# A change to a kernel

A Trainium2 kernel in Tile. Each change is traced through the code before it is run; then its result is given, and at the end why.

## The inputs

From the reference program:

~~~python
D_MODEL = 1024
BATCH = 1
SEQ = 2048
DEPTH = 1
RET_HEADS = 4
RET_DK = 64
RET_DV = 128
RET_CHUNK = 128
RET_ROPE_BASE = 10000.0
SWA_HEADS = 8
SWA_KV_HEADS = 2
SWA_HEAD_DIM = 64
SWA_GROUP = SWA_HEADS // SWA_KV_HEADS
WINDOW = 128
SWA_BLOCK = WINDOW
NUM_BUCKETS = 32
MAX_DISTANCE = 128
RET_QK = RET_HEADS * RET_DK
RET_V = RET_HEADS * RET_DV
SWA_Q = SWA_HEADS * SWA_HEAD_DIM
SWA_KV = SWA_KV_HEADS * SWA_HEAD_DIM
D_MIX = RET_V + SWA_Q
SPLIT_SIZES = (RET_QK, RET_QK, RET_V, RET_V, SWA_Q, SWA_KV, SWA_KV, SWA_Q)
D_IN = sum(SPLIT_SIZES)
NORM_EPS = 1e-6
GN_EPS = 1e-5
NEG_INF = -1e30
kernel_name = "hybrid_retention_swa_sink_layer"
_drawn_inputs = setup_inputs
def setup_inputs(seed: int = 0) -> dict:
    key = jax.random.key(seed)
    ks = jax.random.split(key, 9)
    f32 = jnp.float32
    x = jax.random.normal(ks[0], (BATCH, SEQ, D_MODEL), f32)
    norm_w = 1.0 + 0.02 * jax.random.normal(ks[1], (D_MODEL,), f32)
    w_in = jax.random.normal(ks[2], (D_MODEL, D_IN), f32) * D_MODEL ** -0.5
    ret_norm_w = 1.0 + 0.02 * jax.random.normal(ks[3], (RET_V,), f32)
    q_norm_w = 1.0 + 0.02 * jax.random.normal(ks[4], (SWA_HEAD_DIM,), f32)
    k_norm_w = 1.0 + 0.02 * jax.random.normal(ks[5], (SWA_HEAD_DIM,), f32)
    sinks = 0.5 * jax.random.normal(ks[6], (SWA_HEADS,), f32)
    rel_bias = 0.1 * jax.random.normal(ks[7], (NUM_BUCKETS, SWA_HEADS), f32)
    w_out = jax.random.normal(ks[8], (D_MIX, D_MODEL), f32) * D_MIX ** -0.5
    return {"x": x, "norm_w": norm_w, "w_in": w_in, "ret_norm_w": ret_norm_w,
            "q_norm_w": q_norm_w, "k_norm_w": k_norm_w, "sinks": sinks,
            "rel_bias": rel_bias, "w_out": w_out}
def setup_inputs(seed=0):
    import zlib
    import numpy as np
    out = dict(_drawn_inputs(seed))
    spreads = {}
    factors = {'norm_w': 3.249,
     'ret_norm_w': 7.665,
     'q_norm_w': 8.0,
     'k_norm_w': 8.0,
     'sinks': 8.0,
     'rel_bias': 8.0}
    for name, (base, spread) in spreads.items():
        noise = np.random.default_rng([zlib.crc32(name.encode()), seed]).standard_normal(out[name].shape)
        drawn = base * np.exp(spread * noise) if base else spread * noise
        out[name] = __import__('jax').numpy.asarray(drawn.astype(out[name].dtype))
    for name, factor in factors.items():
        out[name] = (out[name] * factor).astype(out[name].dtype)
    return out
~~~

## The kernel

This version passes the check below. Parts that the changes do not touch are left out, as marked.

~~~python
import bisect
import itertools
import numpy as np
import concourse.bass as bass
import concourse.tile as tile
from concourse import mybir
from concourse._compat import with_exitstack
from concourse.masks import make_identity
F32 = mybir.dt.float32
F32R = mybir.dt.float32r
I32 = mybir.dt.int32
U16 = mybir.dt.uint16
AF = mybir.ActivationFunctionType
ALU = mybir.AluOpType
PSUM = bass.MemoryType.PSUM
DRAM = bass.MemoryType.DRAM
S, D = 2048, 1024
P = 128
NCH = S // P
NP = NCH // 2
HALF = P // 2
KT = D // P
RH, RDK, RDV = 4, 64, 128
AH, KVH, HD = 8, 2, 64
GRP = AH // KVH
NEG = -1e30
NORM_EPS = 1e-6
GN_EPS = 1e-5
RSQRT_MAGIC = 1597463007.0
FIRST_PAIRS = 2
NORMED = 4
BASED = 4
SUMMED = 4
CAP = {"k": 90, "lg": 4, "pT": 2, "vn": 1, "bank": 8}
WIDE = {"k": 512, "lg": 640, "pT": 1280, "vn": 1152}
SMALL, COUNTS = 3, {"ms": 1, "rxt": 1, "rqk0t": 1, "rqk1t": 1, "state": 4, "sT": 2}
SHARE = {"x": 11, "raw": 92, "acc": 58, "wr": 28, "wh": 19, "att": 17, "ret": 35, "rin": 87, "gate": 25, "mix": 53, "norm": 14, "res": 7, "turned": 18, "vn": 3, "first": 5, "block": 3, "rest": 6}
AHEAD_OF = {"x": 5.0, "wh": 8.0}
AHEAD, SPARE, SPARED = 14.5, 5, ("raw", "wr")
STEPS = ((1, 2), (6,), (5,), (7, 4), (3,))
class Turns:
    def __init__(self, many):
        groups = [range(p, min(p + many, NP)) for p in range(0, NP, many)]
        self.all = [(m, p) for step in STEPS for group in groups for m in step for p in group]
        self.at = {mp: i for i, mp in enumerate(self.all)}
        self.first = {m: min(self.at[m, p] for p in range(NP)) for m in range(1, 8)}
FOURS, THREES, TWOS = Turns(4), Turns(3), Turns(2)
OPENING = 4
SEM = 0.06
WARM = 4
BACKLOG = 1.5
LATE = 0.7
CUTS = {"quarters": 1, "eighths": 2, "columns": 3, "bands": 4}
ENDS = {}
CHANGE, LESSER = 0.2, 0.13
PIECE, FIRST, ASKED, LONG, MORE = 256, 193, 320, 5.5, 1.0125
LATER, CROWD, MOST, SOONER = 2.0, 0.25, 2, 22.0
SETTLED, INSIDE = 0.8, 0.3
def change(a, b):
    return 0.0 if a == b else LESSER if 0 < a < 3 and 0 < b < 3 else CHANGE
class Buf:
    def __init__(self, tag=None, shape=None, dtype=F32, name="", share=None, ap=None):
        self.tag, self.shape, self.dtype, self.name, self.share = tag, shape, dtype, name, share
        self.ap, self.left, self.end, self.slot = ap, 0, 0.0, None
        self.writer, self.readers = None, []
    def __call__(self):
        return self.ap
class Part(Buf):
    def __init__(self, whole, of):
        super().__init__()
        self.whole, self.of = whole, of
    def __call__(self):
        return self.of(self.whole())
class Op:
    __slots__ = ("cost", "go", "bufs", "new", "due", "after", "left", "ready", "n", "end", "seen", "set", "label", "by", "many")
class Program:
    def __init__(self, alloc, engines):
        self.ops, self.alloc, self.engines = [], alloc, engines
    def op(self, cost, go, r=(), w=(), due=0.0, table=None, label="", also=(), many=0):
        o = Op()
        o.cost, o.go, o.due, o.after, o.set, o.label, o.many = cost, go, due + SHIFT.get(label, 0.0), [], table, label, many * MORE
        o.n, o.left, o.ready, o.end, o.seen, o.by = len(self.ops), 0, 0.0, 0.0, 0.0, None
        deps = set()
        for b in r:
            if b.writer is not None:
                deps.add(b.writer)
        for b in w:
            if b.writer is not None:
                deps.add(b.writer)
            deps.update(b.readers)
        for b in r:
            b.readers.append(o)
        for b in w:
            b.writer, b.readers = o, []
        o.bufs = list(dict.fromkeys((*r, *w, *also)))
        for b in o.bufs:
            b.left += 1
        o.new = [b for b in (*w, *also) if b.ap is None and b.tag]
        for d in deps:
            if d is not o:
                d.after.append(o)
                o.left += 1
        self.ops.append(o)
        return o
    def emit(self):
        engines = self.engines
        avail = {e: [] for e in engines}
        free = dict.fromkeys(engines, 0.0)
        port, table, bus, cut = 0.0, None, 0.0, 0
        cap = dict(CAP)
        slots = {t: [(0.0, i) for i in range(n)] for t, n in cap.items()}
        used = dict.fromkeys(SHARE, 0)
        count = len(self.ops)
        place, border, asked = 0.0, FIRST, {}
        def late(o, s, occ):
            b, wait = border, 0.0
            while b <= place + o.many:
                a = b - ASKED
                at = s + (a - place) / o.many * occ if a >= place else asked.get(b, -LONG)
                wait = max(wait, at + LONG - s - (b - place) / o.many * occ)
                b += PIECE
            return wait
        def offer(o):
            for e in o.cost:
                bisect.insort(avail[e], (o.due, o.n, o))
# ... lines 126 to 128 left out
        done, now = 0, 0.0
        while done < count:
            best = None
            for e, found in avail.items():
# ... lines 133 to 136 left out
                for due, n, o in found[:48]:
# ... lines 138 to 183 left out
                    if top is None or s < top[0] - 1e-9 or (s < top[0] + 1e-9 and due < top[1]):
                        top = (s, due, n, o, wait, room)
                if top is not None and (best is None or top[:3] < best[0][:3]):
                    best = top, e
            if best is None:
                self.stuck(avail, used, slots)
            (s, _, _, o, wait, room), e = best
            occ, lat, shared = o.cost[e]
# ... lines 192 to 195 left out
            for b in o.new:
                if b.ap is None:
                    b.slot = slots[b.tag].pop(0)[1]
                    if b.share:
                        used[b.share] += 1
                    b.ap = self.alloc(b)
            if e == "Q":
                occ, lat, more = o.cost[e]
                bus = max(bus, s) + occ
                free[e] = max(s + more, bus - BACKLOG)
                o.end = bus + lat
            else:
                if wait:
                    s = s - 2.0 + wait
                if e == "A" and o.set:
                    table = o.set
                free[e] = s + occ
                o.end = s + lat
                if shared:
                    port = s + occ
                if e == "T":
                    s = max(free_before, o.ready, room) if o.set else s
                    s += change(cut, CUTS.get(o.set, 0))
                    cut = ENDS.get(o.set, CUTS.get(o.set, 0))
                    s += late(o, s, occ)
                    while border <= place + o.many:
                        border += PIECE
                    a = border - ASKED
                    while a <= place + o.many:
                        asked[a + ASKED] = s + max(a - place, 0) / max(o.many, 1) * occ if a >= place else asked.get(a + ASKED, s)
                        a += PIECE
                    place += o.many
                    free[e] = s + occ
                    o.end = s + lat
            o.seen = free[e]
            if e == "T" and o.set is None:
                now = max(now, o.due)
            o.go(engines[e])
            done += 1
            if LOG is not None:
                LOG.append((e, s, free[e], o))
            for b in o.bufs:
                b.left -= 1
                b.end = max(b.end, o.end)
                if not b.left and b.tag:
                    bisect.insort(slots[b.tag], (b.end + SEM, b.slot))
                    if b.share:
                        used[b.share] -= 1
            for d in o.after:
                d.left -= 1
                same = len(d.cost) == 1 and e in d.cost and e in ("T", "A", "Q") and not o.label.startswith("load")
                t = o.seen if same and e != "Q" else o.end + SEM
                if e == "Q" and now > 0:
                    t += LATE
                if t > d.ready:
                    d.ready, d.by = t, o
                if not d.left:
                    offer(d)
        self.time = max(free.values())
    def stuck(self, avail, used, slots):
        lines = [f"no operation can go: {used} { {t: len(f) for t, f in slots.items()} }"]
        for e, found in avail.items():
            for due, _, o in found[:4]:
                lines.append(f"{e} {due:.1f} {o.label} needs {[(b.name, b.share) for b in o.new if b.ap is None]}")
        raise RuntimeError("\n".join(lines))
LOG = None
SHIFT = {"store ": -1, "square qk": -0.25, "step": -0.5, "normalise": 0.5, "lo x": -0.5, "add res": 0.5, "hi w": -0.25, "turn by dma": 0.5}
TURN = (1.9635, 2.7, 1.35)
HELD = {"sums": ((3, 1), (3, 7), (5, 2), (5, 3), (5, 4), (5, 5), (6, 4), (6, 6), (6, 7)), "ro": (2, 4, 8, 9, 10, 15), "q": (1, 3, 7, 9, 13), "gates": (5,), "so": (8, 9, 12, 14, 15)}
TURNED = {"q": range(NCH), "qk": range(NCH), "gated": (0, 1, 6, 8, 15)}
EARLIER_Q, EARLIER_K = 3.0, 3.5
SCALED = (-7.0, 3.9)
def dve(n, two=False, lat=0.08):
    return (0.067 + n / 960, 0.067 + n / 960 + lat, two)
def act(n, more=0.0):
    return (0.094 + n / 1200 + more, 0.2 + n / 1200 + more, False)
def pool(n, two=True):
    return (0.05 + n * (2.34e-3 if two else 1.08e-3), 0.13 + n * (2.34e-3 if two else 1.08e-3), True)
def both(n):
    return {"V": dve(n, True)}
def small(n=1):
    return {"V": (0.09 * n, 0.17 * n, True)}
def f32r(n, count):
    t = count * (n / 2400 + 0.0135)
    return {"T": (t, t + 0.2, False)}
def f32(n, count):
    t = count * (n / 600 + 0.01)
    return {"T": (t, t + 0.25, False)}
def turns(count):
    t = 0.104 * count - 0.062
    return {"T": (t, t + 0.25, False)}
def dma(kb, issue=0.45):
    return {"Q": (0.0315 + kb / 320.95, 2.6, issue)}
VALUES = {"T": (2.46, 2.66, False)}
class Order:
    def __init__(self, tc):
        self.tc, self.last = tc, None
    def put(self, ins):
        if self.last is not None:
            self.tc.add_manual_dep(
                ins.ins,
                self.last.ins.name,
                mybir.DependencyInfo(mybir.DependencyClass.NoSync, mybir.DependencyReason.DATA),
                reason="order of the program",
            )
        self.last = ins
        return ins
class Engine:
    def __init__(self, order, engine):
        self.order, self.engine = order, engine
    def __getattr__(self, name):
        op = getattr(self.engine, name)
        return lambda *a, **k: self.order.put(op(*a, **k))
@with_exitstack
def layer(ctx, tc, xt, xfirst, xtok, nw, w_in, w_rn, qkw, sinks, biasg, rope, decays, dmask, gpow, w_out, out):
    nc = tc.nc
    order = Order(tc)
    V, G, A, Q, T = (Engine(order, e) for e in (nc.vector, nc.gpsimd, nc.scalar, nc.sync, nc.tensor))
    const = ctx.enter_context(tc.tile_pool(name="const", bufs=1))
    sbuf = ctx.enter_context(tc.tile_pool(name="pool", bufs=1))
    little = ctx.enter_context(tc.tile_pool(name="small", bufs=1))
    psum = ctx.enter_context(tc.tile_pool(name="psum", bufs=1, space=PSUM))
    dram = ctx.enter_context(tc.tile_pool(name="dram", bufs=1, space=DRAM))
    def alloc(b):
        tag = f"{b.tag}{b.slot}"
        if b.tag == "bank":
            return psum.tile([P, 512], F32, tag=tag, name=b.name)
        if b.tag in WIDE:
            return sbuf.tile([P, WIDE[b.tag]], b.dtype, tag=tag, name=b.name)
        return little.tile(b.shape, F32, tag=tag, name=b.name)
    prog = Program(alloc, {"V": V, "G": G, "A": A, "Q": Q, "T": T})
    op = prog.op
    def kb(name, share, dtype=F32):
        return Buf("k", None, dtype, name, share)
    def hb(name):
        return sb(name, [P, 256])
    def wide(name, share=None):
        return Buf(name, None, F32, name, share)
    def sb(name, shape):
        return Buf(name, shape, F32, name)
    def ps(share="rest", name="m"):
        return Buf("bank", None, F32, name, share)
    def fixed(shape, name, dtype=F32):
        return Buf(name=name, ap=const.tile(shape, dtype, name=name))
    def scratch(shape, name, n, dtype=F32):
        t = dram.tile([n, *shape], dtype, name=name)
        return [Buf(name=name, ap=t[i]) for i in range(n)]
    def given(ap):
        return Buf(ap=ap)
    BESIDE = {"A": (0.4, 3.5, False)}
    def load(b, src, due, kbytes=256, to=lambda t: t, cost=None, also=(), of=lambda t: t):
        op(
            cost or dma(kbytes), lambda e: e.dma_start(to(b()), of(src())), [src], [b], due, label=f"load {b.name}",
            also=also,
        )
    def store(dst, b, due, kbytes=256, of=lambda t: t):
        op(dma(kbytes), lambda e: e.dma_start(dst(), of(b())), [b], [dst], due, label=f"store {b.name}")
    def turn_by_dma(t, to, planes, due, of=None, also=()):
        apart = kb("apart", "turned")
        op(
            {"A": act(1024, 0.12)},
            lambda e: e.activation(
                apart().bitcast(U16).rearrange("p (h c) -> p h c", h=2),
                t().bitcast(U16).rearrange("p (c h) -> p h c", h=2), AF.Copy,
            ),
# ... lines 361 to 371 left out
    def f(t):
        return t.bitcast(F32)
# ... lines 374 to 394 left out
    akv_rows = dram.tile([(NCH + 1) * P, 512], F32, name="aq1_dram")
# ... lines 396 to 402 left out
    def rsqrt(eng, y, x, n, due, yb, xb, tag, cost=None):
# ... lines 404 to 428 left out
    def split(raw, n, due, share, name, scale=None):
# ... lines 430 to 455 left out
    def combine(a, b, alu, n, due, place=None, share=None, name="", scale=None):
# ... lines 457 to 472 left out
    def weights(src, c0, n, scale, base, seq):
        W = {m: [None] * 4 for m in range(1, 8)}
        at = {m: base + seq.first[m] for m in W}
        col, cols = scale
        def raw(q, i, due):
            t = kb("w", "wr")
            k, c = 4 * (q // 2) + i, c0 + q % 2 * n
            load(
                t, given(src[k * P : (k + 1) * P, c : c + n]), due - 3, n // 2, lambda t: t[:, :n],
            )
            return t
        def by(k):
            return (col, k) if k < cols else None
        def part(m, i, t, scale=None):
            W[m][i] = split(t, n, at[m] - 1.5 + 0.1 * i, "wh", "w", scale)
# ... lines 488 to 518 left out
        return W
    def blocks(src, base, seq, keep):
        B, held = {}, {}
        for m, p in seq.all:
            due = base + seq.at[m, p]
            if m in (1, 2):
                late = keep and m == 1 and p < OPENING
                held[m, p] = src(p, m - 1, base + seq.first[6] - 8 + 1.4 * p if late else due - 3)
                if late:
                    continue
            elif m == 6:
                soon = base + seq.first[6] - 4 + 1.4 * p
                a11, a21, a22 = held[1, p], src(p, 2, soon - 4), src(p, 3, soon - 4)
                s1 = held[5, p] = combine(a21, a22, ALU.add, 512, soon, None, "raw", "x")
# ... lines 533 to 536 left out
                if keep:
                    for i, k in enumerate((5, 6, 7, 3)):
                        if (k, p) in HELD["sums"]:
                            sums[k, p] = held[k, p]
                        else:
                            store(keep[i][p], held[k, p], base + seq.at[k, p] + 1)
            B[m, p] = split(held[m, p], 512, due - 0.6, "x", "x")
        return B
    sums = {}
    def kept_blocks(base, seq):
        B = {}
        of = {
            1: lambda p: x_in(2 * p, 0), 2: lambda p: x_in(2 * p, 1), 4: lambda p: x_in(2 * p + 1, 1),
            5: lambda p: s_dram[0][p], 6: lambda p: s_dram[1][p], 7: lambda p: s_dram[2][p], 3: lambda p: s_dram[3][p],
        }
        for m, p in seq.all:
            due = base + seq.at[m, p]
            t = sums.get((m, p))
            if t is None:
                t = kb("x", "raw")
                load(t, of[m](p), due - 2.5)
            B[m, p] = split(t, 512, due - 0.6, "x", "x")
        return B
    def x_in(c, half):
        return given(xt[c, :, half * 512 : half * 512 + 512])
    def x_quarter(p, q, due):
        t = kb("x", "raw")
        load(t, x_in(2 * p + q // 2, q % 2), due)
        return t
    def opening():
        made = []
        for k in range(KT // 2):
            t, hi, lo = kb("x", "raw"), kb("x", "x", F32R), kb("x", "x", F32R)
            load(t, given(xfirst[k]), -4.95 + 0.1 * k)
            parts = []
            for i in range(2):
                c, due = slice(i * 256, (i + 1) * 256), -2.0 + 0.1 * k + 0.01 * i
                h, l = (Part(t, lambda t, c=c: t[:, c]) for t in (hi, lo))
                op(
                    {"A": act(256), "V": dve(256)} if k == 0 else {"A": act(256)},
                    lambda e, t=t, h=h, c=c: e.activation(h(), t()[:, c], AF.Copy) if e is A else e.tensor_copy(h(), t()[:, c]),
                    [t], [h], due, label="hi x", also=(hi, lo),
                )
                op(
                    both(256), lambda e, t=t, h=h, l=l, c=c: e.tensor_tensor(l(), t()[:, c], f(h()), ALU.subtract),
                    [t, h], [l], due, label="lo x", also=(hi, lo),
                )
                parts.append((h, l))
            made.append((hi, lo, parts))
        return made
    turn = Buf(name="turn", ap=())
    def products(B, W, n, base, seq, sink, plus=None, opening=None):
        s, u, t, bank = {}, {}, {}, {}
        def passes(m, acc, xh, xl, cols, k, d, goes_on, parts, which):
            wh, wl = W[m][k]
            def go(e):
                for i in which:
                    a, b = ((xh, wh), (xh, wl), (xl, wh))[i]
                    e.matmul(
                        acc()[:, :n], a()[:, cols], b()[:, :n], start=(not goes_on and k == i == 0),
                        stop=(k == 3 and i == 2), skip_group_check=goes_on,
                    )
            pairs = ((parts[0], wh), (parts[0], wl), (parts[1], wh))
            reads = list(dict.fromkeys(b for i in which for b in pairs[i]))
            op(f32r(n, len(which)), go, reads, [acc, turn], d, label=f"product {m}", also=(xh, xl, wh, wl),
               many=2 * len(which))
        for m, p in seq.all:
            d = base + seq.at[m, p]
            goes_on = m in (2, 4)
            if plus and (m, p) == seq.all[-1]:
                last_product(B[m, p], W[m], d, t[p], p)
                break
            if not goes_on:
                bank[p] = ps("first" if opening else "block", "acc")
            acc = bank[p]
            if m > 1 or p >= OPENING or not opening:
                xh, xl = B[m, p]
                for k in range(4):
                    passes(m, acc, xh, xl, slice(k * P, (k + 1) * P), k, d, goes_on, (xh, xl), (0, 1, 2))
            elif p == OPENING - 1:
                for k, (xh, xl, parts) in enumerate(opening):
                    for which in ((0,), (1,), (2,)) if k < 3 else ((0, 1, 2),):
                        for q in range(OPENING):
                            due = (OPENING * k + q) / 4
                            passes(m, bank[q], xh, xl, slice(q * P, (q + 1) * P), k, due, False, parts[q // 2], which)
            def copy(dst, acc=acc, due=d - 3):
                op(
                    {"A": act(n)}, lambda e: e.activation(dst()[:, :n], acc()[:, :n], AF.Copy),
                    [acc], [dst], due, label="copy " + dst.name,
                )
                return dst
            def add(dst, a, acc=acc, due=d - 3):
                op(
                    {"V": dve(n)}, lambda e: e.tensor_tensor(dst()[:, :n], acc()[:, :n], a()[:, :n], ALU.add),
                    [acc, a], [dst], due, label="add " + dst.name,
                )
                return dst
            def more(dst, a, due):
                op(both(n), lambda e: e.tensor_tensor(dst(), dst(), a(), ALU.add), [dst, a], [dst], due, label="more")
                return dst
            if m == 1:
                if not opening or p >= OPENING:
                    s[p] = copy(kb("s", "acc"))
                elif p == OPENING - 1:
                    for q in range(OPENING):
                        s[q] = copy(kb("s", "acc"), bank[q], 2.6 + q)
            elif m == 2:
                r = plus(p, 0, 0, d) if plus else None
                sink(p, 0, 0, add(r, r) if plus else copy(kb("c", "acc")), d)
            elif m == 6:
                u[p] = add(s[p], s[p])
            elif m == 5:
                t[p] = add(kb("t", "acc"), u[p])
                if plus:
                    more(u[p], plus(p, 1, 0, d + 10), d + 10)
            elif m == 7:
                r = add(kb("r", "acc"), t[p])
                if plus:
                    r = more(plus(p, 1, 1, d), r, d + 1)
                    more(t[p], plus(p, 0, 1, base + seq.at[3, p] - 3), base + seq.at[3, p] - 3)
                sink(p, 1, 1, r, d)
            elif m == 4:
                sink(p, 1, 0, add(u[p], u[p]), d)
            else:
                sink(p, 0, 1, add(t[p], t[p]), d)
    def last_product(x, w, d, t, p):
        xh, xl = x
        for c in (slice(0, 384), slice(384, 512)):
            acc, n = ps("block", "acc"), c.stop - c.start
            for k in range(4):
                wh, wl = w[k]
                def go(e, acc=acc, c=c, n=n, wh=wh, wl=wl, k=k):
                    for j, (a, b) in enumerate(((xh, wh), (xh, wl), (xl, wh))):
                        e.matmul(
                            acc()[:, :n], a()[:, k * P : (k + 1) * P], b()[:, c], start=(k == j == 0),
                            stop=(k == 3 and j == 2),
                        )
                op(f32r(n, 3), go, [xh, xl, wh, wl], [acc, turn], d, label="product 3", many=6)
            r = Part(t, lambda t, c=c: t[:, c])
            op(
                {"V": dve(n)}, lambda e, r=r, acc=acc, n=n: e.tensor_tensor(r(), acc()[:, :n], r(), ALU.add), [acc, t], [r],
                d - 3, label="add t", also=(t,),
            )
            store(given(out[2 * p + 1, :, 512 + c.start : 512 + c.stop]), r, d + 1, n // 2)
    def spill(to, n):
        def sink(p, row, col, b, due):
            store(to[col][2 * p + row], b, due + 4, n // 2, lambda t: t[:, :n])
        return sink
    def norms(base, step):
        for c in range(NCH):
            for j in range(2):
                t, q = kb("xk", "norm"), ssq[c // NP]
                load(t, given(xtok[c, :, j * 512 : (j + 1) * 512]), base + step * c - 1)
                op(
                    {"A": act(512, 0.1)},
                    lambda e, t=t, q=q, c=c, j=j: e.activation(
                        t(), t(), AF.Square, accum_out=q()[:, c % NP, j : j + 1]
                    ),
                    [t], [t, q], base + step * c, label="square x",
                )
        due = base + step * NCH
        ms = sb("ms", [P, NCH])
        for i in range(2):
            h = slice(i * NP, (i + 1) * NP)
            op(
                small(), lambda e, i=i, h=h: e.tensor_tensor(ms()[:, h], ssq[i]()[:, :, 0], ssq[i]()[:, :, 1], ALU.add),
# ... lines 703 to 715 left out
    def retention(at):
        for i, (t, r) in enumerate(zip(factors, (rstd_all, rsq_all))):
            def go(e, t=t, r=r, i=i):
                by, many = "p (c m) h -> p c m h", [P, NCH // BASED, BASED, RH]
                e.tensor_tensor(
                    t().rearrange(by, m=BASED), dec()[:, i].unsqueeze(1).to_broadcast(many),
                    r().rearrange("p (c m) -> p c m", m=BASED).unsqueeze(3).to_broadcast(many), ALU.mult,
                )
            op({"V": (0.25, 0.33, True)}, go, [dec, r], [t], at(0) - 6, label="factors")
        op(
            {"V": (0.25, 0.33, True)}, lambda e: e.tensor_tensor(squares(), factors[0](), factors[0](), ALU.mult),
            [factors[0]], [squares], at(0) - 6, label="factors",
        )
        chunks = []
        for c in range(NCH):
            due = at(c)
            a, v = kb("a", "rin"), kb("v", "rin")
            a0, a1 = (Part(a, lambda t, s=s: t[:, s]) for s in (slice(0, 384), slice(384, 512)))
            v0, v1 = (Part(v, lambda t, s=s: t[:, s]) for s in (slice(0, 256), slice(256, 512)))
            soon = due - (EARLIER_K if c in TURNED["qk"] else 0)
            load(a0, rq_dram[0][c], soon - 3, 192, also=(a,))
            load(a1, rq_dram[1][c], soon - 3, 64, also=(a,), of=lambda t: t[:, 0:128])
            if c % NP == 0:
                phases = kb("phases", "rin")
                load(phases, given(rope[c // NP]), soon - 3)
            load(v0, rq_dram[1][c], due - 3, 128, also=(v,), of=lambda t: t[:, 128:384])
            load(v1, aq_dram[1][c], due - 3, 128, also=(v,), of=lambda t: t[:, 256:512])
            tcos, tsin, qk = kb("tcos", "ret"), kb("tsin", "ret"), kb("qk", "ret")
            for i, t in enumerate((tcos, tsin)):
                def go(e, t=t, a=a, phases=phases, o=c % NP * 64 + i * 32):
                    h = "p (h f) -> p h f"
                    e.tensor_tensor(
                        t().rearrange(h, f=32), a().rearrange(h, f=32),
                        phases()[:, o : o + 32].unsqueeze(1).to_broadcast([P, 16, 32]), ALU.mult,
                    )
                op(both(512), go, [a0, a1, phases], [t], soon, label="rotary", also=(a,))
            for i, alu in enumerate((ALU.subtract, ALU.add)):
                def go(e, i=i, alu=alu, tcos=tcos, tsin=tsin, qk=qk):
                    r = "p (h a f) -> p h a f"
                    x, y = (tcos, tsin) if i == 0 else (tsin, tcos)
                    e.tensor_tensor(
                        qk().rearrange("p (a b f) -> p a b f", b=2, f=32)[:, :, i, :],
                        x().rearrange(r, h=2, f=32)[:, 0],
                        y().rearrange(r, h=2, f=32)[:, 1],
                        alu,
                    )
                op(both(256), go, [tcos, tsin], [qk], soon + 0.1, label="rotary sum")
            def go(e, qk=qk, c=c):
                for h in range(RH):
                    k = qk()[:, 256 + h * RDK : 256 + (h + 1) * RDK]
                    e.activation(k, k, AF.Copy, scale=factors[1]()[:, c, h : h + 1])
# ... lines 767 to 771 left out
                def go(e, pt=pt, qk=qk):
                    for i in range(4):
                        e.transpose(pt()[:, i * P : (i + 1) * P], qk()[:, i * P : (i + 1) * P], ident())
# ... lines 775 to 778 left out
        halves = (slice(0, 64), slice(64, 128))
# ... lines 780 to 784 left out
                def go(e, ro=ro, pro=pros[i], i=i, moves=moves):
                    for to, of in moves:
                        e.activation(
                            ro()[to, :].rearrange("p (a b d) -> p a b d", a=2, b=2)[:, :, i, :],
                            pro()[of, 0:256].rearrange("p (a d) -> p a d", a=2), AF.Copy,
                        )
# ... lines 791 to 796 left out
            def go(e, st=st, ro=ro, c=c):
                for h in range(RH):
                    e.bn_stats(st()[:, c % NORMED, h, :], ro()[:, h * P : (h + 1) * P])
# ... lines 800 to 805 left out
            def go(e):
                for pr in range(2):
                    for i in range(2):
                        for b, p in enumerate(pkv):
                            h, r = 2 * pr + i, halves[b]
                            e.matmul(
                                p()[halves[i], pr * P : (pr + 1) * P], qk()[r, 256 + h * 64 : 256 + (h + 1) * 64],
                                v()[r, h * P : (h + 1) * P], start=True, stop=True,
                            )
# ... lines 815 to 818 left out
            def go(e):
                for pr in range(2):
                    for b, q in enumerate(halves):
                        for i, r in enumerate(halves):
                            o, k = 256 + pr * 64, pr * P + b * 64
                            e.matmul(
                                pros[i]()[q, o : o + 64], qkT()[r, 256 + k : 256 + k + 64], qkT()[r, k : k + 64],
                                start=True, stop=True,
                            )
                for pr in range(2):
                    for b in range(2):
                        for i, r in enumerate(halves):
                            o, k = pr * P, pr * P + b * 64
                            if states[b]:
                                e.matmul(
                                    pros[i]()[halves[i ^ b], o : o + P], qkT()[r, k : k + 64], states[b]()[r, o : o + P],
                                    start=(pr == 0), stop=False, skip_group_check=True,
                                )
            return go, [qkT] + [t for t in states[:2] if t], pros, sT, 2.5 if c == 0 else 3.2
        def outputs(c, pros, sTs):
            *_, v, v0, v1 = chunks[c]
            def go(e):
                for pr in range(2):
                    for i in range(2):
                        for b, r in enumerate(halves):
                            s, h = slice(pr * P, (pr + 1) * P), 2 * pr + i
                            e.matmul(
                                pros[i]()[halves[i ^ b], s], sTs[i]()[r, pr * 64 : pr * 64 + 64], v()[r, h * P : (h + 1) * P],
                                start=(c == b == pr == 0), stop=(pr == 1), skip_group_check=True,
                            )
            return go, [*sTs, v0, v1], pros, [v], 2
        for step in range(-1, NCH + 1):
# ... lines 851 to 866 left out
            if 0 <= step < NCH:
# ... lines 868 to 872 left out
                many += n
            def go(e, made=made):
                for m in made:
                    m(e)
# ... lines 877 to 908 left out
                    def go(e, state=state):
                        for pr in range(2):
                            s = state()[:, pr * P : (pr + 1) * P]
                            e.activation(s, s, AF.Copy, scale=gp()[:, pr : pr + 1])
# ... lines 913 to 917 left out
        of = lambda t: t()[:, c0 : c0 + NORMED].rearrange("p c h -> p (c h)")
        for go, r, w in (
            (lambda e: e.tensor_tensor(mdif(), sv(1), sv(4), ALU.subtract), [st], [mdif]),
            (lambda e: e.tensor_tensor(vsum(), sv(2), sv(5), ALU.add), [st], [vsum]),
            (lambda e: e.tensor_tensor(msum(), sv(1), sv(4), ALU.add), [st], [msum]),
            (lambda e: e.scalar_tensor_tensor(mdif(), mdif(), 0.25, mdif(), op0=ALU.mult, op1=ALU.mult), [mdif], [mdif]),
            (
# ... lines 925 to 941 left out
            def go(e, ro=ro, c=c):
                for h in range(RH):
                    hs, k = slice(h * P, (h + 1) * P), c % NORMED * RH + h
                    e.activation(ro()[:, hs], ro()[:, hs], AF.Identity, scale=rg()[:, k : k + 1], bias=nmu()[:, k : k + 1])
# ... lines 946 to 985 left out
        at = akv_rows[c * P : (c + 1) * P, 128:256]
# ... lines 987 to 992 left out
        def go(e):
            for b in range(9):
                for u, q in enumerate(QUARTERS):
                    for g, r in enumerate((L, H)):
                        t = pTs[g]()[q, :].rearrange("p (i b s) -> p i b s", b=5, s=32)
                        k = b // 5
                        if b == 4:
                            x = t[:, 0:4, 4, :]
                            part, x = pavs[u]()[r, 0 : 2 * P], bass.AP(x.tensor, x.offset, [x.ap[0], [512, 2], [160, GRP], [1, 32]])
                            part = part.rearrange("p (k i s) -> p k i s", k=2, s=32)
                        else:
                            part, x = pavs[u]()[r, k * P : (k + 1) * P].rearrange("p (i s) -> p i s", s=32), t[:, 4 * k : 4 * k + 4, b - 4 * k, :]
                        e.matmul(
                            part, n()[q, b * P + g * 64 : b * P + g * 64 + 64], x, start=(b == 0), stop=(b in (4, 8)),
                            skip_group_check=True,
                        )
# ... lines 1009 to 1011 left out
            def go(e, so=so, k=k):
                for u in range(4):
                    e.activation(
                        so().rearrange("p (i u s) -> p i u s", u=4, s=32)[:, :, u, :],
                        pavs[u]()[:, k * P : (k + 1) * P].rearrange("p (i s) -> p i s", s=32), AF.Copy,
                    )
# ... lines 1018 to 1023 left out
    def free_of(pair):
        return [free_of.of[pair]] if pair in free_of.of else []
    free_of.of = {}
# ... lines 1027 to 1030 left out
        at = 2 * (p - FIRST_PAIRS * (p >= FIRST_PAIRS)) + row
# ... lines 1032 to 1054 left out
        def by_token(t):
            return t()[:, c0 : c0 + n].unsqueeze(2).to_broadcast([P, n, 10])
# ... lines 1057 to 1064 left out
    L, H = slice(0, 64), slice(64, 128)
    QUARTERS = [slice(i * 32, i * 32 + 32) for i in range(4)]
# ... lines 1067 to 1069 left out
        def go(e):
            e.tensor_tensor(
                qn().rearrange(hd, d=HD), a().rearrange(hd, d=HD), fac()[:, 0:8].unsqueeze(2).to_broadcast([P, 8, HD]),
                ALU.mult,
            )
# ... lines 1075 to 1077 left out
        op(both(512), go, [a, facs], [qn], soon, label="qn")
# ... lines 1079 to 1095 left out
            def go(e):
                for i in range(4):
                    e.transpose(pq()[:, i * P : (i + 1) * P], qn()[:, i * P : (i + 1) * P], ident())
# ... lines 1099 to 1102 left out
            def go(e):
                e.activation(
                    here().rearrange("p (b t) -> p b t", t=P)[:, 1:3, :], pk()[:, 0:P].unsqueeze(1).to_broadcast([P, 2, P]),
                    AF.Copy, scale=wqk(),
                )
# ... lines 1108 to 1122 left out
        def go(e):
            for (k, i), (b, j) in where.items():
                for u, q in enumerate(QUARTERS):
                    for g, r in enumerate((L, H)):
                        o = i * P + u * 32
                        e.matmul(
                            pls[g, b]()[q, j * 160 : j * 160 + 160], qTs[k]()[r, o : o + 32],
                            ks_t()[r, k * 256 + u * 32 : k * 256 + u * 32 + 160], start=True, stop=True,
                        )
# ... lines 1132 to 1148 left out
                def go(e, pl=pl, outs=outs, nmps=nmps, bias=bias, items=items, g=g):
                    for (k, i), out, nmp, bt in zip(items, outs, nmps, bias):
                        o, h = where[k, i][1] * 160, 2 * i + g
                        e.tensor_tensor_reduce(
                            out(), pl()[:, o : o + 160], bt()[:, g * 160 : g * 160 + 160],
                            1.0, nsnk()[:, h : h + 1], ALU.add, ALU.min, nmp(),
                        )
# ... lines 1156 to 1160 left out
                def go(e, outs=outs, nmps=nmps, denps=denps):
                    for out, nmp, denp in zip(outs, nmps, denps):
                        e.activation(out(), out(), AF.Exp, scale=-1.0, bias=nmp(), accum_out=denp())
# ... lines 1164 to 1196 left out
        def go(e):
            e.tensor_tensor(es(), den(), es(), ALU.add)
            e.reciprocal(rden(), es())
# ... lines 1200 to 1217 left out
            def go(e):
                gv = g().rearrange("p (m g d) -> p m g d", g=KVH, d=HD)
                rden = rden_all[c // SUMMED]()[:, c % SUMMED, :].rearrange("p (m g) -> p m g", g=KVH).unsqueeze(3)
                e.tensor_tensor(gv, gv, rden.to_broadcast([P, GRP, KVH, HD]), ALU.mult)
# ... lines 1222 to 1224 left out
            def go(e):
                for i in range(4):
                    e.transpose(pm()[:, i * P : (i + 1) * P], o()[:, i * P : (i + 1) * P], ident())
# ... lines 1228 to 1235 left out
    def gates(p, row, col, b, due):
        c = 2 * p + row
        if row == col == 0:
            done, due, g = due, GATE[0] + p * GATE[1], b
            if p not in HELD["gates"]:
                store(g_dram[p], b, done)
                g = kb("g", "gate")
                load(g, g_dram[p], due - 4)
            gate(0, c, due, g)
        else:
            need = 3 * n7 + (THREES.at[1 + col, p] if row else THREES.first[6] - 4 + 1.4 * p)
            gate(col, c, max(due + 0.5, GATE[0] + 0.5, need - LEAD), b)
    def residual(p, row, col, due):
        res = kb("res", "res")
        load(res, given(xtok[2 * p + 1 - row, :, col * 512 : (col + 1) * 512]), due - 4)
        return res
    def result(p, row, col, b, due):
        store(given(out[2 * p + 1 - row, :, col * 512 : (col + 1) * 512]), b, due + 1)
# ... lines 1254 to 1258 left out
    def go(e):
        for _ in range(WARM):
            e.matmul(pw()[:, 0:256], zero.broadcast_to([P, P]), zero.broadcast_to([P, 256]), start=True, stop=True)
# ... lines 1262 to 1266 left out
        label="no values",
    )
    n7 = 7 * NP
    def small_loads(due):
        for t, src in ((gp, gpow), (dec, decays), (tri, dmask), (wr, w_rn), (snk, sinks), (wq, qkw)):
            load(t, given(src), due, 16)
# ... lines 1273 to 1276 left out
    products(B2, W2, 512, 0, FOURS, qk_sums, opening=opening())
# ... lines 1278 to 1292 left out
WIN = (57.0, 4.75)
RET = (121.5, 1.95)
GATE = (136.0, 6.45)
LEAD = 5.0
_SHAPES = {
# ... lines 1298 to 1301 left out
def _columns():
    rq, rk, rv, rg, sq, sk, sv, sg = np.split(
        np.arange(2816), np.cumsum([256, 256, 512, 512, 512, 128, 128])
    )
    half = lambda a, h: a.reshape(RH, 2, 32)[:, h, :].ravel()
    pairs = lambda a: a.reshape(KVH, GRP, HD).transpose(1, 0, 2).ravel()
    return np.concatenate(
        [half(rq, 0), half(rk, 0), half(rq, 1), half(rk, 1), rv[:256], pairs(sq), sk, sv, rv[256:], rg, pairs(sg)]
    )
def _rows():
    swa = 512 + np.arange(512).reshape(KVH, GRP, HD).transpose(1, 0, 2).ravel()
    return np.concatenate([np.arange(512), swa])
def _constants():
# ... lines 1315 to 1323 left out
    tri = np.tile((k[None, :] >= k[:, None]).astype(np.float32), (2, 1))
# ... lines 1325 to 1327 left out
def _bias_index():
    dist = np.arange(P)[:, None] + P - np.arange(2 * P)[None, :]
    n = np.maximum(dist, 0)
    large = 16 + (np.log(np.maximum(n, 1) / 16.0) / np.log(8.0) * 16).astype(np.int64)
    bucket = np.where((dist >= 0) & (dist < P), np.where(n < 16, n, np.minimum(large, 31)), -1)
    first = np.where(np.arange(2 * P)[None, :] < P, -1, bucket)
    return np.stack([np.concatenate([b[u : u + 32, u : u + 160] for u in range(0, P, 32)]) for b in (first, bucket)])
def kernel(x, norm_w, w_in, ret_norm_w, q_norm_w, k_norm_w, sinks, rel_bias, w_out):
# ... lines 1336 to 1345 left out
    given = {
# ... lines 1347 to 1352 left out
        "qkw": np.tile(np.stack([q_norm_w, k_norm_w], axis=1), (KVH, 1)),
# ... lines 1354 to 1363 left out
    for name, shape in _SHAPES.items():
# ... lines 1365 to 1367 left out
        args.append(nc.dram_tensor(f"in_{name}", shape, F32, kind="ExternalInput").ap())
    out = nc.dram_tensor("out_0", (NCH, P, D), F32, kind="ExternalOutput").ap()
# ... lines 1370 to 1374 left out
~~~

## The check

Each version is built for the chip and then run in the instruction-level simulator with its race detector on. The run must end, and the outputs must be finite and agree with the reference within bounds. A version can fail by a data race, a semaphore race, a deadlock, NaN or inf, wrong values, a read of memory that it has not written, or a refusal by the build. The simulator fills memory that was never written with NaN and refuses most reads of bytes that still belong to an earlier tile. Tile gives a tile its slot at its first write; tiles of one tag take their slots in the order in which the code first writes them, while other ready work may be reordered; a deadlock over slots is found when the kernel is built.

## Change 1, to the kernel above

~~~diff
--- before.py
+++ after.py
@@ -39,12 +39,15 @@
 AHEAD, SPARE, SPARED = 14.5, 5, ("raw", "wr")
 STEPS = ((1, 2), (6,), (5,), (7, 4), (3,))
 class Turns:
-    def __init__(self, many):
+    def __init__(self, many, apart=False):
         groups = [range(p, min(p + many, NP)) for p in range(0, NP, many)]
         self.all = [(m, p) for step in STEPS for group in groups for m in step for p in group]
+        if apart:
+            self.all.remove((3, 0))
+            self.all.insert(self.all.index((4, groups[-1][0])), (3, 0))
         self.at = {mp: i for i, mp in enumerate(self.all)}
         self.first = {m: min(self.at[m, p] for p in range(NP)) for m in range(1, 8)}
-FOURS, THREES, TWOS = Turns(4), Turns(3), Turns(2)
+FOURS, THREES, TWOS = Turns(4), Turns(3, True), Turns(2)
 OPENING = 4
 SEM = 0.06
 WARM = 4
@@ -260,6 +263,8 @@
         raise RuntimeError("\n".join(lines))
 LOG = None
 SHIFT = {"store ": -1, "square qk": -0.25, "step": -0.5, "normalise": 0.5, "lo x": -0.5, "add res": 0.5, "hi w": -0.25, "turn by dma": 0.5}
+TILED = {0: (8, 56)}
+TILE_GAP = 0.0055
 TURN = (1.9635, 2.7, 1.35)
 HELD = {"sums": ((3, 1), (3, 7), (5, 2), (5, 3), (5, 4), (5, 5), (6, 4), (6, 6), (6, 7)), "ro": (2, 4, 8, 9, 10, 15), "q": (1, 3, 7, 9, 13), "gates": (5,), "so": (8, 9, 12, 14, 15)}
 TURNED = {"q": range(NCH), "qk": range(NCH), "gated": (0, 1, 6, 8, 15)}
@@ -277,6 +282,9 @@
     return {"V": (0.09 * n, 0.17 * n, True)}
 def f32r(n, count):
     t = count * (n / 2400 + 0.0135)
+    return {"T": (t, t + 0.2, False)}
+def tiled(n, count):
+    t = count * (n / 2400 + TILE_GAP)
     return {"T": (t, t + 0.2, False)}
 def f32(n, count):
     t = count * (n / 600 + 0.01)
@@ -587,38 +595,42 @@
     turn = Buf(name="turn", ap=())
     def products(B, W, n, base, seq, sink, plus=None, opening=None):
         s, u, t, bank = {}, {}, {}, {}
-        def passes(m, acc, xh, xl, cols, k, d, goes_on, parts, which):
+        def piece(e, m, acc, x, cols, k, i, rows=None, goes_on=False, start=False, stop=False):
+            a, b = ((x[0], W[m][k][0]), (x[0], W[m][k][1]), (x[1], W[m][k][0]))[i]
+            r = slice(0, P) if rows is None else slice(rows * HALF, rows * HALF + HALF)
+            e.matmul(acc()[:, :n], a()[r, cols], b()[r, :n], start=start, stop=stop, skip_group_check=goes_on or rows is not None)
+        def passes(m, acc, x, cols, k, d, goes_on, parts, which):
             wh, wl = W[m][k]
             def go(e):
                 for i in which:
-                    a, b = ((xh, wh), (xh, wl), (xl, wh))[i]
-                    e.matmul(
-                        acc()[:, :n], a()[:, cols], b()[:, :n], start=(not goes_on and k == i == 0),
-                        stop=(k == 3 and i == 2), skip_group_check=goes_on,
-                    )
+                    piece(e, m, acc, x, cols, k, i, None, goes_on, not goes_on and k == i == 0, k == 3 and i == 2)
             pairs = ((parts[0], wh), (parts[0], wl), (parts[1], wh))
             reads = list(dict.fromkeys(b for i in which for b in pairs[i]))
-            op(f32r(n, len(which)), go, reads, [acc, turn], d, label=f"product {m}", also=(xh, xl, wh, wl),
+            op(f32r(n, len(which)), go, reads, [acc, turn], d, label=f"product {m}", also=(*x, wh, wl),
                many=2 * len(which))
-        for m, p in seq.all:
+        def halves(slots, d):
+            if not any(slots):
+                return
+            made, reads, writes = [], [], []
+            for both_halves in slots:
+                for rows, j, q in both_halves:
+                    m, p = chain[j]
+                    x, w, (k, i) = B[m, p], W[m][q // 3], divmod(q, 3)
+                    made.append((m, bank_of[j], x, slice(k * P, (k + 1) * P), k, i, rows, True,
+                                 rows == 1 and q == 0 and m not in (2, 4), rows == 0 and q == 11))
+                    reads += (x[i == 2], w[i == 1])
+                    writes.append(bank_of[j])
+            def go(e):
+                for a in made:
+                    piece(e, *a)
+            op(tiled(n, len(slots)), go, list(dict.fromkeys(reads)), [*dict.fromkeys(writes), turn], d,
+               label="product", many=2 * len(made))
+        def begin(m, p):
+            if m not in (2, 4):
+                bank[p] = ps("first" if opening else "block", "acc")
+            return bank[p]
+        def finish(m, p, acc):
             d = base + seq.at[m, p]
-            goes_on = m in (2, 4)
-            if plus and (m, p) == seq.all[-1]:
-                last_product(B[m, p], W[m], d, t[p], p)
-                break
-            if not goes_on:
-                bank[p] = ps("first" if opening else "block", "acc")
-            acc = bank[p]
-            if m > 1 or p >= OPENING or not opening:
-                xh, xl = B[m, p]
-                for k in range(4):
-                    passes(m, acc, xh, xl, slice(k * P, (k + 1) * P), k, d, goes_on, (xh, xl), (0, 1, 2))
-            elif p == OPENING - 1:
-                for k, (xh, xl, parts) in enumerate(opening):
-                    for which in ((0,), (1,), (2,)) if k < 3 else ((0, 1, 2),):
-                        for q in range(OPENING):
-                            due = (OPENING * k + q) / 4
-                            passes(m, bank[q], xh, xl, slice(q * P, (q + 1) * P), k, due, False, parts[q // 2], which)
             def copy(dst, acc=acc, due=d - 3):
                 op(
                     {"A": act(n)}, lambda e: e.activation(dst()[:, :n], acc()[:, :n], AF.Copy),
@@ -659,6 +671,41 @@
                 sink(p, 1, 0, add(u[p], u[p]), d)
             else:
                 sink(p, 0, 1, add(t[p], t[p]), d)
+        first, last = TILED.get(base // NP // 7, (len(seq.all), 0))
+        chain, bank_of = seq.all[first:last], []
+        for m, p in seq.all:
+            d = base + seq.at[m, p]
+            if plus and (m, p) == seq.all[-1]:
+                last_product(B[m, p], W[m], d, t[p], p)
+                break
+            if first <= seq.at[m, p] < last:
+                j = seq.at[m, p] - first
+                bank_of.append(begin(m, p))
+                halves([([(1, j, 0)] + ([(0, j - 2, 11)] if j > 1 else []))], d)
+                if j > 1:
+                    finish(*chain[j - 2], bank_of[j - 2])
+                for of in ((1, 2), (3, 4, 5), (6, 7, 8), (9, 10, 11)):
+                    halves([[(1, j, q)] + ([(0, j - 1, q - 1)] if j else []) for q in of], d)
+                if j == len(chain) - 1:
+                    halves([[(0, j - 1, 11)] if j else []], d + 0.5)
+                    if j:
+                        finish(*chain[j - 1], bank_of[j - 1])
+                    for of in ((0, 1, 2), (3, 4, 5), (6, 7, 8), (9, 10, 11)):
+                        halves([[(0, j, q)] for q in of], d + 0.5)
+                    finish(*chain[j], bank_of[j])
+                continue
+            acc, x, goes_on = begin(m, p), None, m in (2, 4)
+            if m > 1 or p >= OPENING or not opening:
+                x = B[m, p]
+                for k in range(4):
+                    passes(m, acc, x, slice(k * P, (k + 1) * P), k, d, goes_on, x, (0, 1, 2))
+            elif p == OPENING - 1:
+                for k, (xh, xl, parts) in enumerate(opening):
+                    for which in ((0,), (1,), (2,)) if k < 3 else ((0, 1, 2),):
+                        for q in range(OPENING):
+                            due = (OPENING * k + q) / 4
+                            passes(m, bank[q], (xh, xl), slice(q * P, (q + 1) * P), k, due, False, parts[q // 2], which)
+            finish(m, p, acc)
     def last_product(x, w, d, t, p):
         xh, xl = x
         for c in (slice(0, 384), slice(384, 512)):
~~~

### Trace

1. The diff, hunk by hunk.
- `Turns(many, apart)`: `THREES` moves `(3, 0)` in front of `(4, 6)`; this alters the `at` and `first` indices of `THREES`.
- `TILED = {0: (8, 56)}` and `TILE_GAP`: constants.
- `tiled`: a cost formula for TensorE.
- `piece`, `passes`, `halves`, `begin`, `finish`: matmuls can take 64 rows, `a()[r, cols]` and `b()[r, :n]`, into `acc()[:, :n]` (tag `bank`, shares `first` and `block`).
- The new main loop: entries `first..last` of `seq.all` run as half-row matmuls, with `finish` delayed by two entries.

2. Which call is tiled. `products(B2, W2, 512, 0, FOURS, qk_sums, opening=opening())` has base 0, so `first, last = 8, 56`. Other bases take the default `(56, 0)`, so the range is empty and the path is the old one. Those calls are left out; the `THREES` use at `3 * n7` suggests key 3. The order of FOURS is: 0–3 (1,0..3), 4–7 (2,0..3), 8–11 (1,4..7), 12–15 (2,4..7), 16–23 m=6, 24–31 m=5, 32–47 (7,0..3),(4,0..3),(7,4..7),(4,4..7), 48–55 m=3. The chain has 48 entries, j=0 is (1,4) and j=47 is (3,7). The opening entries 0–7 stay untiled.

3. The `THREES` move. Step (7,4) becomes 7:0,1,2; 4:0,1,2; 7:3,4,5; 4:3,4,5; 7:6,7; (3,0); 4:6,7. Does (3,0) break `bank[p]` or `t[p]`? It opens a new `bank[0]` after (4,0) has finished with the old one, and `t[0]` was made at (5,0) and last read at (7,0). (4,6) and (4,7) use `bank[6]` and `bank[7]`, which stay untouched. One more `block` bank is wanted while two are live: 3, equal to `SHARE["block"] = 3`. That fits.

4. Coverage. Entry j gets rows=1 for q=0..11 at trip j. It gets rows=0 for q=0..10 at trip j+1 (`q - 1` for q=1..11) and q=11 at trip j+2. At j=47 the tail adds (0,46,11) and (0,47,0..11). With `divmod(q, 3)` giving k and i, all 24 half products appear once each. `reads` picks `x[i == 2]` and `w[i == 1]`, matching `piece`. Both operands use the same slice `r`, so they start at the same partition, 0 or 64, and the output spans 128 partitions by 512 columns, one bank.

5. Start flags. `rows == 1 and q == 0 and m not in (2, 4)` marks the first write of a new bank; all others accumulate. For m=2, entry j=4 is (2,4) on the bank of j=0. Its first matmul is at trip 4, while `finish` of j=0 (the copy into `s[4]`) is recorded at trip 2. The program's reader dependency puts that copy first. For (4,0) at j=28, the bank is that of (7,0) at j=24, finished at trip 26. The gap of four exceeds the delay of two in every group, so the values are intact.

6. Delayed `finish` dependencies. (6,0) at j=8 needs `s[0]` from the opening; (6,4) at j=12 needs `s[4]` from trip 2. `u[p]`, `t[p]` are made eight entries before use and `finish` runs in chain order. No missing key arises.

7. Live banks. The share is `first` (5) because `opening` is given. A bank is released at the `finish` of its last entry. Trips 0–3 open four banks, and trips 4–7 reuse them. Trip 8 needs a new bank for (6,0): the banks of j=4 and j=5 were finished at trips 6 and 7, so j=6 and j=7 are live, plus the new one: 3. In the (7,4) step, j=24..27 open four. At trip 24, j=22 and j=23 are live plus one: 3. At trip 25, j=23, 24, 25: 3. At trip 27, j=24..27: 4. At trip 32, j=30, 31 and the new one: 3; trip 33: j=31, 32, 33; trip 35: 4. The maximum stays within 5. At trip 0 opening banks still awaiting their copy are freed by operations that do not depend on the chain. How `x` and `wh` shares admit longer lifetimes depends on lines of `emit` that are left out; an entry needs `B` of j, j-1, j-2 at once, six tiles of the 11.

8. Row tiles and banks. The Trainium skill, "PSUM — Partial Sum Buffer", states that column tiles may share a bank but different row tiles may not access one bank at the same time, that software has to synchronise them, and that two TensorE writes from different row tiles of one tiling mode into one bank and quadrant raise the collision or give wrong sums. The Trainium skill, "TensorE: Matmul & The Clock Gate", says matmuls of different row groups run concurrently, starting and ending in program order. Queue order therefore does not keep them apart. Do two row tiles write one bank?

Within a slot the design uses different banks: at trip 1 the sequence is (1,b1,0), then (1,b1,1), (0,b0,0), (1,b1,2), (0,b0,1). Neighbours differ in bank. Bank b0 itself, however, gets rows 64–127 at trip 0 and rows 0–63 at trip 1, all 128 output partitions each time. Trip 0 ends with (1,b0,11). Then follow (1,b1,0), (1,b1,1), (0,b0,0). Two matmuls of row tile 1 lie between, and no semaphore: `turn` has `ap=()` and only orders the emission, and `Order.put` adds `NoSync` edges. Tile gives two TensorE instructions queue order only.

9. A middle trip, j=10. Trip 9 ends (1,b9,11), (0,b8,10). Trip 10 runs (1,b10,0), (0,b8,11), (1,b10,1), (0,b9,0). Between (1,b9,11) and (0,b9,0) stand two matmuls on row tile 0 and two on row tile 1. A matmul on the same row tile has to follow the earlier one through the same part of the array, so (1,b10,0) starting means (1,b9,11) has streamed, and (0,b9,0) starts after it in program order. The one-slot lag visible in `q - 1` and the q=11 leftover exists to build this separation. At trip 1 the two row-1 matmuls give the same spacing. This corrects step 8 in part: the steady state has a physical gap, though not a semaphore.

10. The tail, j=47. Trip 47 ends (1,b47,11), (0,b46,10). Then `halves([[(0, j - 1, 11)]])` gives (0,b46,11), and next comes (0,b47,0). Between (1,b47,11) and (0,b47,0) are two row-0 matmuls of 512 columns on b46 and no row-1 matmul. (0,b46,10) runs alongside (1,b47,11); (0,b46,11) takes a further full slot; (0,b47,0) follows it. By in-order completion, (1,b47,11) ends before (0,b46,10) ends, and (0,b47,0) shares its row tile with two earlier matmuls. The gap is a slot here as well, by timing. `finish` of j=46 waits on b46 for another engine and places no wait on TensorE between the two writes of b47.

11. The entry edge. Entry 7, (2,3), is a full 128-row matmul into `bank[3]`; the next is (1,b0,0) in a fresh bank. No shared bank there.

12. Weighing. Values, flags, keys and bank counts close. The one open access is the accumulation by row tile 0 onto a bank that row tile 1 wrote. The passing code never does this: its row tiles go to separate tiles (`pkv[b]`, `pros[i]`, `pavs[u]`, `pls[g, b]`), and `outputs` separates them by quadrant. The new code does it on all 48 banks, first at (0,b0,0), and no printed line carries a wait between the two row tiles; the separation of steps 9 and 10 rests on timing, while the rule demands synchronisation by software. A race detector that goes by synchronisation is expected to report that pair as a PSUM bank conflict on every schedule. A stall over shares at build time is possible but unshown.

Verdict before the run: it fails with a data race (chance of passing: 42 in 100).

### Result

The version failed with a data race.

~~~text
PsumBankConflict: PSUM bank conflict (core 0): PE WRITE(acc_419) and the earlier PE WRITE(acc_419) both use PSUM bank 5, partitions 0-31, and nothing orders them: the earlier instruction is PE instruction #112 and engine PE is only synchronized with PE instructions through #64. PSUM collision: two Tensor Engine matmuls from different row tiles (stationary operands at SBUF partitions 64 and 0, tiling mode 64x128) write the same PSUM bank quadrant (partitions 0-127 and 0-127) without ordering. The PE array runs different row tiles of one tiling mode concurrently; on trn2 this is NRT error 1004 (PSUM_COLLISION) at 4 or more fp32 columns per matmul and silently wrong sums at 1-2 columns.
Prior Instruction I-444 :  PE Matmult out=[dt.float32@acc_419_set:[[512, 128], [1, 512]]] in=[dt.float32r@w_202_set+32768:[[512, 64], [1, 512]], dt.float32r@x_324_set+33152:[[512, 64], [1, 128]]] start_tensor_calc=False stop_tensor_calc=False tile_size=(64, 128) tile_position=(64, 0) 
Current Instruction I-453 :  PE Matmult out=[dt.float32@acc_419_set:[[512, 128], [1, 512]]] in=[dt.float32r@w_140_set:[[512, 64], [1, 512]], dt.float32r@x_323_set:[[512, 64], [1, 128]]] start_tensor_calc=False stop_tensor_calc=False tile_size=(64, 128) tile_position=(0, 0) 
~~~

## Trying a fix

Step 8 found it. I-444 is the last row-64 product, `q` 11, into the first chained bank, `acc_419`; I-453 is (0,b0,0). PE is synchronized only through #64, short of #112. Each entry needs another engine's access between its two row tiles, the tail included.

~~~diff
--- before.py
+++ after.py
@@ -618,5 +618,5 @@
                     x, w, (k, i) = B[m, p], W[m][q // 3], divmod(q, 3)
                     made.append((m, bank_of[j], x, slice(k * P, (k + 1) * P), k, i, rows, True,
-                                 rows == 1 and q == 0 and m not in (2, 4), rows == 0 and q == 11))
+                                 rows == 1 and q == 0 and m not in (2, 4), q == 11))
                     reads += (x[i == 2], w[i == 1])
                     writes.append(bank_of[j])
@@ -687,4 +687,9 @@
                 for of in ((1, 2), (3, 4, 5), (6, 7, 8), (9, 10, 11)):
                     halves([[(1, j, q)] + ([(0, j - 1, q - 1)] if j else []) for q in of], d)
+                seen, acc = sb("sT", [P, 1]), bank_of[j]
+                op(
+                    {"V": dve(1)}, lambda e, seen=seen, acc=acc: e.tensor_copy(seen(), acc()[:, 0:1]),
+                    [acc], [seen], d - 3, label="between row tiles",
+                )
                 if j == len(chain) - 1:
                     halves([[(0, j - 1, 11)] if j else []], d + 0.5)
~~~

The one-column read waits for the last row-64 write, and the first row-0 write waits for the read, on all 48 entries. Reused banks already have such a reader in `finish`. The `stop` flag before the read copies the existing pattern of m 1 and 2. `sT` adds no space if its slots are as `COUNTS` suggests. Remaining risks are the altered schedule, a stall over shares, and a hidden fault from the longer tile lifetimes. Chance of passing: 77 in 100.

The patched version passed the check.

The run confirms that the column read between the row tiles orders them in the simulator; the patched version was not run on a chip. The patch cures the fault. It adds a wait for each entry: in the middle of the chain only (0,j-1,10), (1,j+1,0), (0,j-1,11) and (1,j+1,1) of the chain's products stand between (1,j,11) and it, and TensorE work queued after it is held. The try says that each entry needs another engine's access; that is one way to get the wait, and a bank for each row tile would also keep the two apart. No run tested the `stop` hunk alone, so its need is unproven. `sT` rests on left-out lines. No other printed place needs mending.

## Why change 1 failed

The rule of the Trainium skill, "PSUM — Partial Sum Buffer", decides it: software must synchronise row tiles that write one bank. In the passing kernel these matmuls always used all 128 rows, so queue order sufficed. The page records an error or wrong sums when such writes overlap. Whether this pair overlaps on a chip was not run, and nothing printed settles it.

The trace in hindsight. Steps 8 and 12 decided it.

Step 8, "Neighbours differ in bank": the first two matmuls of trip 1, (1,b1,0) and (1,b1,1), both write b1; they share a row tile, so this does no harm.

Step 6, "made eight entries before use": `t[4..7]` are first used twelve entries later (`t[4]`: entries 28 to 40 of FOURS).

Step 7, "six tiles of the 11": at trip j only `x[1]` of j-2 is still read, since `q` 10, the last to read its `x[0]`, ran at trip j-1. Five tiles at most are needed at once.

Step 12, "all 48 banks": 12 of the 48 entries (m=2, m=4) reuse one, so 36 `acc` buffers.

Step 12, "never does this": for `b != i`, `outputs` adds row tile `b` onto `pros[i]()[halves[i ^ b], s]`, which the `states[b]` matmuls wrote from row tile `i`. Its read of `sTs` likely orders them; those lines are left out.

Steps 2, 3 and 7 rested partly on left-out lines; the failing version built and the patched version passed, so no stall over shares arose in either. The timing gap of steps 9 and 10 is a guess, not run on a chip.

To carry over. When matmuls from different row tiles of one tiling mode write the same PSUM bank and quadrant, as when one accumulation is split over two row tiles, look for a semaphore wait or an explicit drain between the last matmul of one tile and the first of the other. Queue order, `NoSync` edges and a few matmuls in between do not count as that wait or drain.
